# A change to a kernel

A Trainium2 kernel in raw Bass. Each change is traced through the code before it is run; then its result is given, and at the end why.

## The inputs

From the reference program:

~~~python
D_MODEL = 1024
BATCH = 1
SEQ = 1024
DEPTH = 1
D_MIX = D_MODEL
RWKV_HEADS = 8
RWKV_HEAD_DIM = 64
D_RWKV = RWKV_HEADS * RWKV_HEAD_DIM
DECAY_RANK = 64
ICLR_RANK = 64
GATE_RANK = 128
D_SHIFT = 3 * D_RWKV + DECAY_RANK + ICLR_RANK + GATE_RANK
S5_GROUP_CH = 16
D_S5 = D_MIX - D_RWKV
S5_GROUPS = D_S5 // S5_GROUP_CH
S5_STATE = 64
D_IN = D_SHIFT + D_S5
N_MEM = 256
XATTN_HEADS = 4
XATTN_HEAD_DIM = D_MODEL // XATTN_HEADS
N_EXPERT_GROUPS = 4
EXPERTS_PER_GROUP = 8
N_EXPERTS = N_EXPERT_GROUPS * EXPERTS_PER_GROUP
EXPERT_TOP_K = 2
D_EXPERT = 512
MOE_BLOCK = 128
RMS_EPS = 1e-6
GN_EPS = 64e-5
L2_EPS = 1e-12
kernel_name = "hybrid_rwkv7_s5_memxattn_hiermoe"
~~~

The reference program's inputs, by name, type and shape:

~~~text
x: float32 [1, 1024, 1024]
mem: float32 [1, 256, 1024]
norm_mix_w: float32 [1, 1024]
w_in: float32 [1, 1024, 2304]
mu_shift: float32 [1, 1792]
w0: float32 [1, 512]
w_decay_up: float32 [1, 64, 512]
a0: float32 [1, 512]
w_iclr_up: float32 [1, 64, 512]
w_gate_up: float32 [1, 128, 512]
k_k: float32 [1, 512]
k_a: float32 [1, 512]
r_k: float32 [1, 8, 64]
ln_x_w: float32 [1, 512]
ln_x_b: float32 [1, 512]
s5_lam_re: float32 [1, 32, 64]
s5_lam_im: float32 [1, 32, 64]
s5_log_dt: float32 [1, 32]
s5_b_re: float32 [1, 32, 64, 16]
s5_b_im: float32 [1, 32, 64, 16]
s5_c_re: float32 [1, 32, 16, 64]
s5_c_im: float32 [1, 32, 16, 64]
s5_d: float32 [1, 32, 16]
w_glu: float32 [1, 512, 512]
b_glu: float32 [1, 512]
w_mix_out: float32 [1, 1024, 1024]
norm_xattn_w: float32 [1, 1024]
norm_mem_w: float32 [1, 1024]
w_q: float32 [1, 1024, 1024]
w_k: float32 [1, 1024, 1024]
w_v: float32 [1, 1024, 1024]
w_o: float32 [1, 1024, 1024]
norm_moe_w: float32 [1, 1024]
w_router_group: float32 [1, 1024, 4]
b_router_group: float32 [1, 4]
w_router_expert: float32 [1, 4, 1024, 8]
b_router_expert: float32 [1, 4, 8]
w_exp_gate: float32 [1, 32, 1024, 512]
w_exp_up: float32 [1, 32, 1024, 512]
w_exp_down: float32 [1, 32, 512, 1024]
norm_final_w: float32 [1024]
~~~

## The kernel

This version passes the check below. Parts that the changes do not touch are left out, as marked.

~~~python
from contextlib import ExitStack
import concourse.bass as bass
import numpy as np
from concourse import mybir
F32 = mybir.dt.float32
I32 = mybir.dt.int32
U32 = mybir.dt.uint32
ALU = mybir.AluOpType
ACT = mybir.ActivationFunctionType
AX_X = mybir.AxisListType.X
ds = bass.ds
P = 128
D = 1024
T = 1024
KT = D // P
TT = T // P
HEADS, HD = 8, 64
J = HEADS * HD // P
CH = 64
NC = T // CH
N_SHIFT = 14
GROUPS, GC, NS = 32, 16, 64
PAIRS = GROUPS // 2
# ... lines 24 to 27 left out
NE, NG, EPG = 32, 4, 8
FE = 512
OVER = 2 * T // P - 1
SLOTS = (NE + OVER) * P
# ... lines 32 to 42 left out
def program(nc, I, out, stop=99):
    ctx = ExitStack()
    with ctx:
# ... lines 46 to 48 left out
        def sem(name):
            if name not in sems:
                sems[name] = ctx.enter_context(nc.semaphore(name))
# ... lines 52 to 58 stand in the diff
        }
        def once(event):
            return next((name, events.index(event) + 1) for name, events in ONCE.items() if event in events)
        def reach(event):
            return sem(once(event)[0]), 1
        def reached(event):
            return sem(once(event)[0]), once(event)[1]
        arena = sb("arena", [P, 50 * 1024])
        def unit(a, n=1):
            return arena[:, a * 1024:(a + n) * 1024]
        ident = sb("ident", [P, P])
# ... lines 70 to 81 left out
        banks = [ctx.enter_context(nc.psum_tensor(f"bank{i}", [P, 512], F32)) for i in range(8)]
# ... lines 83 to 92 left out
        X = unit(8, 8).rearrange("p (i d) -> p i d", i=TT)
# ... lines 94 to 97 left out
        junk = unit(16)
        zeros = unit(17)
        SHIFTED = [12, 13] + [4 * kind + j for j in range(J) for kind in range(3)]
        ss = small[:, 0:8]
# ... lines 102 to 113 left out
        Vt = unit(4, 4).rearrange("p (i c) -> p i c", i=TT)
        Gt = unit(0, 4).rearrange("p (i c) -> p i c", i=TT)
        rks = sb("rks", [P, TT, HEADS])
        Yt = unit(16, 4).rearrange("p (i c) -> p i c", i=TT)
        def half(u, i):
            return unit(u + i // 2)[:, 512 * (i % 2):512 * (i % 2) + 512]
        jx = lambda v: v.rearrange("p (j x) -> p j x", j=J)
        ARc = [jx(half(42, i)) for i in range(4)]
        BKz = [unit(44 + s).rearrange("p (h x) -> p h x", h=HEADS) for s in range(2)]
        BKc = [jx(half(20, i)) for i in range(2)]
        BKT = [jx(half(46, i)) for i in range(4)]
        UV = [half(48, i).rearrange("p (h v) -> p h v", h=HEADS) for i in range(2)]
        V0 = [half(49, i).rearrange("p (h v) -> p h v", h=HEADS) for i in range(2)]
        PM = [unit(8 + i).rearrange("p (h x) -> p h x", h=HEADS) for i in range(4)]
        TTbd = [jx(half(12, i)) for i in range(4)]
        LTbd = [jx(half(15, i)) for i in range(2)]
# ... lines 130 to 136 stand in the diff
        PIECES = {(0, 1): (0, 0), (1, 0): (0, 1), (1, 1): (0, 2), (2, 0): (0, 3),
                  (2, 1): (1, 0), (3, 1): (1, 1), (4, 1): (1, 2), (5, 0): (1, 3)}
        def pairs(eng, pair):
            pair(eng, -1, 1, True, False)
            with eng.Fori(0, 3) as i:
                pair(eng, i * 2, 0, True, True)
# ... lines 143 to 149 stand in the diff
        Xg = unit(35, 4).rearrange("p (g c) -> p g c", g=GROUPS)
        Toe = unit(12, 4).rearrange("p (g x) -> p g x", g=GROUPS)
# ... lines 152 to 187 left out
        wmix = unit(8, 8).rearrange("p (k n) -> p k n", k=KT)
        tokring = [unit(16 + s).rearrange("p (k t) -> p k t", k=KT) for s in range(2)]
# ... lines 190 to 222 left out
        s8 = [unit(46)[:, 896 + 8 * i:904 + 8 * i] for i in range(14)]
        gates = sb("gates", [P, 16])
        ints = sb("ints", [P, 48], I32)
        slots_i = ints[:, 0:16]
# ... lines 227 to 233 left out
        d_y = nc.dram_tensor("d_y", (SLOTS, D), F32).ap()
# ... lines 235 to 256 left out
        def _(pool):
# ... lines 258 to 273 left out
            pool.nop().then_inc(*reach("consts_a"))
# ... lines 275 to 280 left out
            for h in (0, 64):
# ... lines 282 to 285 left out
                for lv in range(6):
                    m = 1 << lv
                    v = lmask[h:h + 64, lv, :].rearrange("p (b x) -> p b x", x=2 * m)
                    step(pool.memset(v[:, :, 0:m], 1.0))
# ... lines 290 to 295 stand in the diff
            pool.dma_start(d_w2, w2all).then_inc(sem("s5_stored"), 16)
            pool.wait_ge(*reached("trig_ready"))
# ... lines 298 to 302 left out
            for event, unit_ in (("reset_a", resets[0]), ("reset_b", resets[J - 1])):
                if event == "reset_a":
                    pool.wait_ge(sem("s5_stored"), 64)
                else:
                    pool.wait_ge(sem("elem_done"), J - 1)
                step(pool.memset(unit_, 1.0))
                step(pool.memset(unit_.rearrange("p (c x) -> p c x", x=CH)[:, :, 0:1], 0.0))
                pool.sem_inc(*reach(event))
            pool.wait_ge(sem("pt_ready"), 2 + 14)
            step(pool.memset(unit(44, 2), 0.0))
            pool.wait_ge(sem("elem_done"), J)
            for v in (unit(14)[:, 0:512], unit(49)[0:64, :]):
                step(pool.memset(v, 0.0))
# ... lines 316 to 321 stand in the diff
            for v, pat, base in ((io32, [[1, NE]], 0), (io4b, [[1, NG]], 8), (io8b, [[1, EPG]], 16), (io128, [[P, NE]], 0),
                                 (ioM, [[P, 7]], P), (ioO, [[1, OVER]], 0)):
                step(pool.iota(v, pat, base=base, channel_multiplier=0, allow_small_or_imprecise_dtypes=True))
            step(pool.iota(tokid, [[P, TT]], base=0, channel_multiplier=1))
            step(pool.memset(zint, 0))
# ... lines 327 to 334 stand in the diff
            pool.wait_ge(sem("xn_stored0"), 16 + 64)
            pool.wait_ge(sem("xn_stored1"), 16 + 64)
            def gather_block(s, n, ns, lead):
                idx_loaded, xb_loaded = (sem("idx_loaded0"), sem("xb_loaded0")) if s == 0 else (sem("idx_loaded1"), sem("xb_loaded1"))
                pool.wait_ge(sem("xT_ps"), n * 2 + 2 * lead)
                pool.dma_start(idx[s], d_slot[ds(n * P, P), :]).then_inc(idx_loaded, 16)
# ... lines 341 to 343 left out
            with pool.Fori(0, NE // 2) as bb:
# ... lines 345 to 351 left out
            pool.wait_ge(sem("y_stored0"), n_over * 16 + (16 + 16 * (NE // 2)))
            pool.sem_inc(sem("pool_waits"), 1)
            pool.wait_ge(sem("y_stored1"), 16 + 16 * (NE // 2))
# ... lines 355 to 361 left out
        def _(sp):
            for q in range(2):
                sp.dma_start(X[:, 4 * q:4 * q + 4, :], I["x"][0].rearrange("(i p) d -> p i d", p=P)[:, 4 * q:4 * q + 4, :]).then_inc(sem(f"x_loaded{q}"), 16)
            sp.wait_ge(*reached("consts_a"))
            for name, (a, k) in ROWS.items():
                src = I[name][0]
                if name == "r_k":
                    src = src.rearrange("(j h) c -> j (h c)", j=J)
                elif name.startswith("s5_lam"):
                    src = src.rearrange("(q h) c -> q (h c)", q=PAIRS)
                else:
                    src = src.rearrange("(k p) -> k p", p=P)
                sp.dma_start(prow[a:a + k, :], src).then_inc(sem("params_loaded"), 16)
            sp.dma_start(ldt, I["s5_log_dt"][0].rearrange("(q h) -> q h", q=PAIRS)).then_inc(sem("s5_loaded"), 16)
            for a, n in enumerate(("re", "im")):
                sp.dma_start(Braw[a], I["s5_b_" + n][0].rearrange("(q h) n i -> (h n) q i", h=2)).then_inc(sem("s5_loaded"), 16)
# ... lines 378 to 385 stand in the diff
                sp.wait_ge(sem("z_done"), pos * 2 + 2)
                sp.dma_start(wring[s], w_in[:, :, ds(column, P)]).then_inc(sem("win_loaded0") if s == 0 else sem("win_loaded1"), 16)
            with sp.Fori(0, 2) as i:
# ... lines 389 to 392 left out
            with sp.Fori(0, J // 2) as jj:
# ... lines 394 to 396 left out
            sp.dma_start(wgu[:, :], I["w_gate_up"][0]).then_inc(sem("wgu_loaded"), 16)
            sp.wait_ge(*reached("bd_zero"))
            sp.wait_ge(sem("tokens_evac"), 2 * TT)
            def stage(p, par):
                for h in range(2):
# ... lines 402 to 405 left out
                    for q in range(2):
                        sp.dma_start(BKz[h][64 * q:64 * q + 64, q:HEADS:2, :],
                                     BK[64 * q:64 * q + 64, :, ds(c, 1), :].rearrange("p j o x -> p j (o x)")).then_inc(loaded, 16)
                    sp.dma_start(BKc[h], BK[:, :, ds(c, 1), :].rearrange("p j o x -> p j (o x)")).then_inc(loaded, 16)
                    sp.dma_start(ARc[2 * par + h], AR[:, :, ds(c, 1), :].rearrange("p j o x -> p j (o x)")).then_inc(loaded, 16)
            def stage_values(p):
                for h in range(2):
                    loaded = sem("uv_loaded0") if h == 0 else sem("uv_loaded1")
                    sp.wait_ge(sem("y_ps"), p * 2 + (h + 3))
                    for v in (UV, V0):
                        sp.dma_start(v[h][64:128, :, :], Vt[64 * h:64 * h + 64, ds(p, 1), :].rearrange("p o (h v) -> p (o h) v", h=HEADS)
# ... lines 417 to 423 left out
            sp.wait_ge(sem("ops_loaded0"), 64 * (NC // 2))
            sp.wait_ge(sem("ops_loaded1"), 64 * (NC // 2))
            sp.wait_ge(sem("s5_stored"), 64)
            sp.wait_ge(sem("u_stored"), 16)
# ... lines 428 to 441 stand in the diff
            sp.dma_start(wmix[:, 0:4, :], wm[:, 0:4, :]).then_inc(sem("wmix_loaded"), 16)
# ... lines 443 to 447 left out
            xrows = I["x"][0].rearrange("(i p) d -> p i d", p=P)
            sp.wait_ge(sem("z_stored"), 16 * TAU)
            sp.dma_start(zT, d_z.rearrange("(j p) a c -> p j (a c)", p=P)).then_inc(sem("zT_loaded"), 16)
            sp.dma_start(wmix[:, 4:8, :], wm[:, 4:8, :]).then_inc(sem("wmix_loaded"), 16)
            sp.wait_ge(*reached("gn_done"))
            sp.dma_start(Xr, xrows).then_inc(sem("xr_loaded"), 16)
            sp.wait_ge(sem("ymix_rwkv"), TT)
# ... lines 455 to 469 stand in the diff
            sp.dma_start(wvo[:, 0:4, :], wv[:, 0:4, :]).then_inc(sem("wv_loaded"), 16)
            with sp.Fori(0, KT // 2 - 1) as mm:
                for s in range(2):
                    sp.wait_ge(sem("k_ps"), mm * 2 + (s + 3))
                    sp.dma_start(wkr[s], wk[:, :, ds(mm * 256 + (2 + s) * P, P)]).then_inc(sem("wk_loaded0") if s == 0 else sem("wk_loaded1"), 16)
            sp.dma_start(wvo[:, 4:8, :], wv[:, 4:8, :]).then_inc(sem("wv_loaded"), 16)
            sp.wait_ge(sem("v_ps"), 4)
            sp.dma_start(wvo, I["w_o"][0].rearrange("(k p) n -> p k n", p=P)).then_inc(sem("wo_loaded"), 16)
            def load_expert(s, e, n, lead):
# ... lines 479 to 481 left out
                sp.dma_start(WG[s], I["w_exp_gate"][0, ds(e, 1)].rearrange("o (p k) n -> p (o k) n", p=P)).then_inc(g, 16)
                if lead:
                    sp.wait_ge(sem("up_ps"), n + lead)
                sp.dma_start(WU[s], I["w_exp_up"][0, ds(e, 1)].rearrange("o (p k) n -> p (o k) n", p=P)).then_inc(u, 16)
                if lead:
                    sp.wait_ge(sem("dn_ps"), n * 2 + 2 * lead)
                sp.dma_start(WD[s], I["w_exp_down"][0, ds(e, 1)].rearrange("o (p k) n -> p (o k) n", p=P)).then_inc(d, 16)
            sp.dma_start(wrt[:, :, 0:NG], I["w_router_group"][0].rearrange("(k p) g -> p k g", p=P)).then_inc(sem("router_loaded"), 16)
            for g in range(NG):
                sp.dma_start(wrt[:, :, NG + EPG * g:NG + EPG * g + EPG], I["w_router_expert"][0, g].rearrange("(k p) e -> p k e", p=P)).then_inc(sem("router_loaded"), 16)
            sp.dma_start(brt[:, 0:NG], I["b_router_group"].to_broadcast((P, NG))).then_inc(sem("router_loaded"), 16)
            sp.dma_start(brt[:, NG:NG + NE], I["b_router_expert"].rearrange("a g e -> a (g e)").to_broadcast((P, NE))).then_inc(sem("router_loaded"), 16)
            sp.dma_start(gainp, I["norm_moe_w"][0].rearrange("(p k) -> p k", p=P)).then_inc(sem("router_loaded"), 16)
# ... lines 495 to 504 left out
            sp.wait_ge(*reached("slots_ready"))
# ... lines 506 to 511 left out
            sp.wait_ge(sem("dn_ps"), n_over * 2 + (4 + 2 * NE))
# ... lines 513 to 530 left out
        def _(pe):
# ... lines 532 to 632 left out
                    pe.wait_ge(sem("Y_ready"), c + 2)
# ... lines 634 to 641 left out
                    pe.wait_ge(sem("TS_ready"), p * 12 + (11 + h))
# ... lines 643 to 670 left out
                    pe.wait_ge(sem("TS_ready"), n * 12 + (h - 1))
# ... lines 672 to 674 left out
            def pair_pe(pe, p, par, prep, state):
# ... lines 676 to 679 left out
                for lv in range(6):
                    for gap in range(2):
                        for h in range(2 if prep and lv else 0):
                            if gap == 0:
                                pe.wait_ge(sem("TS_ready"), n * 12 + (2 * lv - 1 + h))
# ... lines 685 to 713 left out
            pe.wait_ge(*reached("sprev_ready"))
            pe.wait_ge(sem("e_evac"), 8)
            for q4 in range(4):
                for h in range(2):
# ... lines 718 to 720 left out
                    for x in range(4):
                        q = 4 * q4 + x
                        o = banks[n % 4][:, x * P:(x + 1) * P]
                        r = slice(64 * h, 64 * h + 64)
                        pe.matmul(o, Toe[:, 2 * q + h, :], Xg[:, 2 * q + h, :], start=True, stop=False)
# ... lines 726 to 731 stand in the diff
            for m4 in range(4):
                for h in range(2):
                    n = 2 * m4 + h
                    if n >= 4:
                        pe.wait_ge(sem("glu_evac"), n - 3)
                    for k in range(4):
# ... lines 738 to 764 stand in the diff
            pe.sem_inc(sem("k_ps"), 2)
            pe.wait_ge(sem("hT_ready"), 4 + 2 * 10)
            pe.wait_ge(sem("mix_added"), 4 + 2 * TT)
            with pe.Fori(0, KT // 2) as mm:
# ... lines 769 to 896 left out
            pe.wait_ge(*reached("slots_ready"))
            n_over = pe.value_load(nover_i[0:1, :], min_val=0, max_val=OVER)
            with pe.Fori(0, OVER) as o:
                with pe.If(o < n_over):
                    n, ns = o + NE, o + NE // 2
                    tokens_pe(0, n, ns)
                    gate_pe(0, n, ns)
                    up_pe(0, n, ns)
# ... lines 905 to 916 stand in the diff
            with act.Fori(0, tiles // 2) as i:
                for s in range(2):
                    if stored:
                        act.wait_ge(sem("xn_stored0") if s == 0 else sem("xn_stored1"), i * 16 + 16)
                    scale_act(act, src, base, i * 2 + s, s)
                    if with_tile is not None:
                        with_tile(i * 2 + s, s)
        def scale_act(act, src, base, i, s):
            act.wait_ge(sem("xs_free"), i + (base + 1))
            act.activation(xs[s], src[:, ds(i, 1), :].rearrange("p o (k d) -> p (o k) d", k=KT),
                           ACT.Copy, scale=rstd[:, ds(i, 1)]).then_inc(sem("xs_ready"), 1)
        @block.scalar
# ... lines 929 to 937 stand in the diff
            act.activation(a5["rho"], a5["are"], ACT.Exp)
            act.activation(a5["r8"], a5["are"], ACT.Exp, scale=float(TAU))
            act.activation(a5["sn"], a5["rr"], ACT.Sin)
            act.activation(a5["cs"], a5["ra"], ACT.Sin).then_inc(*reach("s5_trig"))
            act.wait_ge(*reached("c_ps"))
            act.wait_ge(sem("s5_loaded"), 96)
            for a in range(2):
                for h in range(2):
                    for r in range(4):
                        act.activation(Cst[a][64 * h:64 * h + 64, 4 * r:4 * r + 4, :],
                                       banks[5 + a][0:64, r * P:(r + 1) * P].rearrange("n (q h o) -> n h q o", h=2, o=GC)[:, h, :, :],
                                       ACT.Copy).then_inc(sem("c_evac"), 1)
            act.sem_inc(sem("z_evac"), 4)
            def u_act(j):
                for h in range(2):
                    act.wait_ge(sem("z_done"), 4 + 2 * j + h + 1)
                    act.activation(uT[:, j, :].rearrange("p (a c) -> p a c", a=TAU)[:, :, 64 * h:64 * h + 64],
                                   banks[2 * (j % 2) + h][:, :].rearrange("p (c a) -> p a c", a=TAU), ACT.Copy).then_inc(sem("z_evac"), 1)
            def tile_act(pos):
                s = pos % 2
                act.wait_ge(sem("pt_ready"), pos - 4 + 1)
                for h in range(2):
                    act.wait_ge(sem("z_done"), 4 + 2 * pos + h + 1)
                    act.activation(zbuf[s][:, 1 + 512 * h:513 + 512 * h], banks[2 * s + h][:, :], ACT.Copy).then_inc(sem("z_evac"), 1)
            for j in range(4):
                u_act(j)
            for n in range(8):
                act.wait_ge(sem("w1_ps"), n + 1)
                act.activation(W1[n // 4][:, 4 * (n % 4):4 * (n % 4) + 4, :].rearrange("p q x -> p (q x)"), banks[4 + n % 2][:, :], ACT.Copy).then_inc(sem("w1_evac"), 1)
            tile_act(4)
            tile_act(5)
            for n in range(8):
                act.wait_ge(sem("kk_ps"), n + 1)
                q4, h = n // 2, n % 2
                act.activation(KK[:, 8 * q4 + h:8 * q4 + 8:2, :], banks[6 + h][0:16, :].rearrange("p (q x) -> p q x", q=4), ACT.Copy).then_inc(sem("kk_evac"), 1)
# ... lines 973 to 977 left out
            act.activation(small[:, 63:64], small[:, 8:9], ACT.Copy).then_inc(*reach("dwda_ready"))
# ... lines 979 to 1004 left out
            for i in range(TT):
                b = 2 * (i % 2)
                act.wait_ge(sem("tok_ps"), i + 1)
                act.activation(Vt[:, i, :], banks[b][:, :], ACT.Copy).then_inc(sem("tokens_evac"), 1)
                act.activation(Gt[:, i, :], banks[b + 1][:, :], ACT.Copy).then_inc(sem("tokens_evac"), 1)
            act.wait_ge(*reached("rks_ps"))
            act.activation(rks.rearrange("p i h -> p (i h)"), banks[4][:, 0:64], ACT.Copy).then_inc(*reach("rks_ready"))
            act.sem_inc(sem("Y_ready"), 2)
# ... lines 1013 to 1018 left out
            def pair_act(act, p, par, prep, state):
                n, np_ = p + 1, 1 - par
                for h in range(2 if prep else 0):
                    q, c = 2 * np_ + h, n * 2 + h
                    act.wait_ge(sem("PM_ready"), c * 2 + 4)
                    diag(LTbd[h], lambda a: PM[q][0:64, a:HEADS:2, 0:64], sem("LTbd_ready"))
# ... lines 1025 to 1027 left out
                    diag(TTbd[q], lambda a: TS[h][64 * a:64 * a + 64, 1, :, :], sem("TS_ready"))
                for lv in range(6):
                    for gap in range(2):
                        for h in range(2 if prep and lv else 0):
# ... lines 1032 to 1034 left out
                            else:
                                act.wait_ge(sem("TS_new"), n * 12 + (2 * lv + 1 + h))
                                diag(TTbd[2 * np_ + h], lambda a: TS[h][64 * a:64 * a + 64, 1, :, :], sem("TS_ready"))
                        if state and (lv, gap) in PIECES:
                            h, piece = PIECES[lv, gap]
                            c = p * 2 + h
                            if piece == 1:
                                act.wait_ge(sem("U_ps"), c + 1)
                                for q in range(2):
                                    act.activation(UV[h][0:64, q:HEADS:2, :], jx(banks[5][64 * q:64 * q + 64, 0:256]), ACT.Copy).then_inc(sem("U_ready"), 1)
                            elif piece == 3:
                                act.wait_ge(sem("y_ps"), c + 5)
                                act.activation(Yt[64 * h:64 * h + 64, ds(p, 1), :].rearrange("p o c -> p (o c)"),
                                               banks[7][64:128, :], ACT.Copy).then_inc(sem("Y_ready"), 1)
            pairs(act, pair_act)
# ... lines 1050 to 1073 stand in the diff
            norm_act(act, Xm, junk2, 8, 2, 2)
            def keys_act(i, s):
                act.wait_ge(sem("k_ps"), i + 3)
                act.activation(kT[:, ds(i, 1), :].rearrange("p o m -> p (o m)"), banks[s][:, 0:MEM], ACT.Copy).then_inc(sem("kT_ready"), 1)
            norm_act(act, Xr, junk2, 10, TT, 3, halves=sem("mix_added"), with_tile=keys_act)
            def queries_act(t, s):
                for h in range(2):
                    act.wait_ge(sem("q_ps"), t * 2 + (h + 1))
                    act.activation(qr[s][:, 4 * h:4 * h + 4, :].rearrange("p k t -> p (k t)"), banks[h][:, :], ACT.Copy).then_inc(sem("qr_ready"), 1)
            def attend_act(t, s, last):
                act.wait_ge(sem("smx_ready"), t + 1)
                for h in range(XH):
                    act.activation(pr_[:, h, :], banks[2 + h // 2][:, (h % 2) * MEM:(h % 2 + 1) * MEM], ACT.Exp, bias=smx[s][:, h:h + 1],
                                   scale=1.0 / 16.0, accum_out=ssum[s][:, h:h + 1]).then_inc(sem("exp_done"), 1)
# ... lines 1088 to 1090 left out
                for i in range(2):
                    act.activation(pT[:, i, :, :].rearrange("p h t -> p (h t)"), banks[4 + i][:, :], ACT.Copy).then_inc(sem("pT_ready"), 1)
                act.wait_ge(sem("o_ps"), t + 1)
                for h in range(2):
                    act.activation(oR[s][:, 4 * h:4 * h + 4, :].rearrange("p k t -> p (k t)"), banks[6 + h][:, :], ACT.Copy).then_inc(sem("o_ready"), 1)
# ... lines 1096 to 1102 left out
            norm_act(act, Xr, unit(17), 18, TT, 4, stored=True, halves=sem("x_attn"))
            act.wait_ge(*reached("l1_ready"))
            act.activation(e8[0][:, :, 0:NG], e8[0][:, :, 0:NG], ACT.Exp).then_inc(*reach("exp_l1"))
            act.wait_ge(*reached("dv_ready"))
            act.activation(s8[6], s8[6], ACT.Exp).then_inc(*reach("exp_dv"))
            act.wait_ge(*reached("slots_ready"))
# ... lines 1109 to 1121 left out
            def down_act(s, n, ns):
                stored = sem("y_stored0") if s == 0 else sem("y_stored1")
# ... lines 1124 to 1145 left out
                act.activation(unit(16), Xr[:, ds(i, 1), :].rearrange("p o d -> p (o d)"), ACT.Square, accum_out=ss[:, ds(i, 1)]).then_inc(sem("ss_ready"), 1)
# ... lines 1147 to 1150 left out
            dve.wait_ge(sem("ss_ready"), base + tiles)
# ... lines 1152 to 1165 left out
        def _(dve):
# ... lines 1167 to 1172 left out
            def tt(o, a, b, op):
                dve.tensor_tensor(o, a, b, op)
                dve.drain()
            def tsc(o, a, s1, s2, o1, o2=None):
                if o2 is None:
                    dve.tensor_scalar(o, a, s1, None, o1)
                else:
                    dve.tensor_scalar(o, a, s1, s2, o1, o2)
                dve.drain()
# ... lines 1182 to 1306 left out
            dve.wait_ge(sem("y_zeroed"), 16)
# ... lines 1308 to 1351 left out
            def prepare_dve(n, par, h, first):
# ... lines 1353 to 1359 left out
                    dve.wait_ge(sem("TS_ready"), n * 12 + (h - 1))
# ... lines 1361 to 1368 left out
                dve.tensor_tensor(v, v, heads(eye[:, :], 2 * J), ALU.add).then_inc(sem("TS_new"), 1)
            def pair_dve(dve, p, par, prep, state):
# ... lines 1371 to 1374 left out
                for lv in range(6):
                    for gap in range(2):
                        if gap == 1:
                            dve.drain()
                        for h in range(2 if prep and lv else 0):
                            if gap == 0:
                                dve.wait_ge(sem("X_ps"), n * 10 + (2 * lv - 1 + h))
                                dve.tensor_tensor(Xst[h], jx(LB[h][:, 0:256]), heads(lmask[:, lv, :], J), ALU.mult).then_inc(sem("Xst_ready"), 1)
# ... lines 1383 to 1387 left out
                        if state and (lv, gap) in PIECES:
# ... lines 1389 to 1395 left out
                            elif piece == 2:
# ... lines 1397 to 1399 left out
                                for r, x in diagonal:
                                    dve.tensor_tensor(Ztmp[r, :, :], Zbd[r, :, x], jx(banks[5][r, :])[:, :, x], ALU.add)
                                dve.drain()
                                for r, x in diagonal:
                                    g = gcol[r, ds(c, 1), :].rearrange("p o j -> p (o j)").rearrange("p (j o) -> p j o", o=1)
                                    m = dve.tensor_tensor(Zbd[r, :, x], Ztmp[r, :, :], g.to_broadcast((64, J, 64)), ALU.mult)
                                m.then_inc(sem("Z_ready"), 1)
# ... lines 1407 to 1412 stand in the diff
            dve.memset(Rtab.rearrange("p (q c) -> p q c", q=PAIRS)[:, :, 0:1], 0.0)
            dve.wait_ge(sem("e_evac"), 8)
# ... lines 1415 to 1420 stand in the diff
            tg1 = [v.rearrange("p (q c) -> p q c", q=PAIRS)[:, :, 0:SC - 1] for v in (*trig, *zst, *Sprev, *E5)]
            sh = [v.rearrange("p (q c) -> p q c", q=PAIRS) for v in Sprev]
            for o, c in enumerate((ALU.subtract, ALU.add)):
# ... lines 1424 to 1427 left out
                m = dve.tensor_tensor(sh[o][:, :, 1:SC], tg1[6], tg1[7], c)
# ... lines 1429 to 1457 stand in the diff
            for n in range(8):
# ... lines 1459 to 1462 left out
                o = ymixT[:, 4 + m4, :].rearrange("p (c a) -> p a c", a=TAU)[:, 4 * h:4 * h + 4, :]
                dve.tensor_tensor(o, sglu[:, 512 * (n % 2):512 * (n % 2) + 512].rearrange("p (a c) -> p a c", a=4),
                                  zT[:, m4, 512 * h:512 * h + 512].rearrange("p (a c) -> p a c", a=4), ALU.mult).then_inc(sem("ymix_s5"), 1)
            dve.sem_inc(sem("mix_added"), 4)
            dve.wait_ge(sem("xr_loaded"), 16)
            def mix_dve(ii):
                for s in range(2):
                    for h in range(2):
                        dve.wait_ge(sem("mix_ps"), ii * 4 + (4 + 2 * s + h + 1))
# ... lines 1472 to 1484 left out
            def attend_dve(t, s):
# ... lines 1486 to 1493 left out
                dve.tensor_tensor(pr_, pr_, ssum[s].rearrange("p (h o) -> p h o", o=1).to_broadcast((P, XH, MEM)), ALU.mult).then_inc(sem("p_ready"), 1)
# ... lines 1495 to 1522 left out
            dve.tensor_tensor(e8[0][:, :, 0:NG], l1, c3(m1, NG), ALU.subtract).then_inc(*reach("l1_ready"))
# ... lines 1524 to 1532 left out
            dve.tensor_tensor(s8[6], v1, v0, ALU.subtract).then_inc(*reach("dv_ready"))
# ... lines 1534 to 1550 left out
            dve.tensor_tensor(c32[0], MA[:, TT - 1, :], MS[:, TT - 1, :], ALU.add).then_inc(*reach("marks_ready"))
# ... lines 1552 to 1555 left out
            dve.tensor_tensor_scan(c32[2], ones[:, 0:NE], c32[1], 0.0, ALU.mult, ALU.add)
            dve.drain()
            tt(c32[3], c32[2], c32[1], ALU.subtract)
            dve.scalar_tensor_tensor(c32[4], c32[3], float(P), io128, ALU.mult, ALU.subtract)
            dve.drain()
            tsc(c32[4], c32[4], float(NE * P - P), None, ALU.add)
            tt(RK, banks[1][:, 0:256].rearrange("p (i e) -> p i e", i=TT), b3(io128, NE), ALU.add)
            tsc(RT, banks[1][:, 0:256].rearrange("p (i e) -> p i e", i=TT), float(P), None, ALU.is_ge)
            tt(RT, RT, b3(c32[4], NE), ALU.mult)
            tt(RK, RK, RT, ALU.add)
# ... lines 1566 to 1572 stand in the diff
            tsc(e8[4].rearrange("p i e -> p (i e)")[:, 0:OVER], e8[4].rearrange("p i e -> p (i e)")[:, 0:OVER], float(NE - 1), None, ALU.min)
            dve.tensor_copy(eid_i, e8[4].rearrange("p i e -> p (i e)")[:, 0:OVER])
            dve.tensor_copy(nover_i, c32[2][:, NE - 1:NE])
            dve.drain()
            dve.tensor_copy(eid_i[:, 0:1], eid_i[:, 0:1]).then_inc(*reach("slots_ready"))
# ... lines 1578 to 1582 left out
            def tokens_dve(s, n, lead):
                dve.wait_ge(sem("up_ps"), n + lead)
                for q in range(2):
                    dve.wait_ge(sem("xT_ps"), n * 2 + (4 + q + 1))
                    dve.tensor_tensor(xbT[s][:, 4 * q:4 * q + 4, :], banks[q][:, :].rearrange("p (k t) -> p k t", k=4),
                                      gp[:, 4 * q:4 * q + 4, :].to_broadcast((P, 4, P)), ALU.mult).then_inc(sem("xbT_ready"), 1)
# ... lines 1589 to 1616 left out
            dve.wait_ge(sem("ss_ready"), 26 + TT)
# ... lines 1618 to 1639 left out
~~~

## The check

Each version is built for the chip and then run in the instruction-level simulator with its race detector on. The run must end, and the outputs must be finite and agree with the reference within bounds. A version can fail by a data race, a semaphore race, a deadlock, NaN or inf, wrong values, a read of memory that it has not written, or a refusal by the build. The simulator fills memory that was never written with NaN and refuses most reads of bytes that still belong to an earlier tile.

## Change 1, to the kernel above

~~~diff
--- before.py
+++ after.py
@@ -52,7 +52,7 @@
             return sems[name]
         ONCE = {
             "dve_marks": ["rkc_ready", "ldrow_ready", "s5_angle", "w2_ready", "v1_ready", "trig_ready", "kk_ready", "bd_zero2", "states_done",
-                          "sprev_ready", "gn_centred", "gn_var", "gn_done", "l1_ready", "dv_ready", "marks_ready", "slots_ready"],
+                          "gn_centred", "gn_var", "sprev_ready", "gn_done", "l1_ready", "dv_ready", "marks_ready", "slots_a", "slots_ready"],
             "act_marks": ["pcol_ready", "s5_dt", "s5_trig", "dwda_ready", "rks_ready", "gn_sq", "gn_std", "exp_l1", "exp_dv"],
             "pe_marks": ["pcol_ps", "dt_ps", "c_ps", "rks_ps", "logits_ps", "ranks_ps"],
             "pool_marks": ["consts_a", "consts_b", "reset_a", "reset_b", "bd_zero", "toe_zero", "router_consts"],
@@ -130,7 +130,7 @@
         Xbd = [jx(half(22, i)) for i in range(2)]
         TS = [half(23, i).rearrange("p (a j x) -> p a j x", a=2, j=J) for i in range(2)]
         Xst = [jx(unit(24)[:, 256 * i:256 * i + 256]) for i in range(2)]
-        Qst = jx(unit(24)[:, 512:768])
+        Qst = jx(unit(14)[:, 512:768])
         Zbd = jx(unit(14)[:, 0:512])
         Ztmp = jx(unit(14)[:, 768:1024])
         LB = [banks[2], banks[6]]
@@ -143,7 +143,7 @@
                 pair(eng, i * 2 + 1, 1, True, True)
             pair(eng, 6, 0, True, True)
             pair(eng, 7, 1, False, True)
-        gtmp = unit(42, 4)
+        gtmp = unit(12, 4)
         lnwb = unit(24)
         gstat = unit(25)[:, 0:192].rearrange("p (a g) -> p a g", a=3)
         ymixT = unit(26, 8).rearrange("p (k t) -> p k t", k=KT)
@@ -290,6 +290,8 @@
                     keep(v, ALU.is_ge, -m, [[-2 * m, 32 // m], [0, 2 * m]], 1)
                     keep(v, ALU.is_ge, 2 * m - 1, [[2 * m, 32 // m], [0, 2 * m]], -1)
             pool.nop().then_inc(*reach("consts_b"))
+            pool.dma_start(d_y[NE * P:SLOTS, :].rearrange("(b p) d -> p b d", p=P),
+                         zeros.rearrange("p (o d) -> p o d", o=1).to_broadcast((P, OVER, D))).then_inc(sem("y_zeroed"), 16)
             pool.wait_ge(sem("w1_evac"), 8)
             pool.dma_start(d_w1, unit(26, 4)).then_inc(sem("s5_stored"), 16)
             pool.wait_ge(*reached("w2_ready"))
@@ -316,6 +318,7 @@
             pool.sem_inc(*reach("bd_zero"))
             pool.wait_ge(sem("Y_ready"), 2 + NC)
             pool.wait_ge(*reached("states_done"))
+            pool.wait_ge(*reached("gn_var"))
             step(pool.memset(Toe, 0.0))
             pool.sem_inc(*reach("toe_zero"))
             pool.wait_ge(sem("x_attn"), 4 + 2 * TT)
@@ -327,8 +330,10 @@
             pool.sem_inc(*reach("router_consts"))
             pool.dma_start(d_slot.rearrange("(p b) o -> p (b o)", p=P), zint).then_inc(sem("slot_zero"), 16)
             pool.wait_ge(sem("slot_zero"), 16)
-            pool.wait_ge(*reached("slots_ready"))
+            pool.wait_ge(*reached("slots_a"))
             for k in range(2 * TT):
+                if k == TT:
+                    pool.wait_ge(*reached("slots_ready"))
                 pool.indirect_dma_start(d_slot, bass.IndirectOffsetOnAxis(ap=slots_i[:, k:k + 1], axis=0),
                                         tokid[:, k % TT:k % TT + 1], None).then_inc(sem("slot_written"), 16)
             pool.wait_ge(sem("slot_written"), 16 * 2 * TT)
@@ -378,8 +383,6 @@
                 sp.dma_start(Craw[a], I["s5_c_" + n][0].rearrange("(r g) o n -> (g o) r n", r=4)).then_inc(sem("s5_loaded"), 16)
             with nc.allow_non_contiguous_dma(reason="512 skip weights, once"):
                 sp.dma_start(s5d, I["s5_d"][0].rearrange("g i -> i g")).then_inc(sem("s5_loaded"), 16)
-            sp.dma_start(d_y[NE * P:SLOTS, :].rearrange("(b p) d -> p b d", p=P),
-                         zeros.rearrange("p (o d) -> p o d", o=1).to_broadcast((P, OVER, D))).then_inc(sem("y_zeroed"), 16)
             sp.dma_start(wdi[0:64, :], I["w_decay_up"][0]).then_inc(sem("lora_loaded"), 16)
             sp.dma_start(wdi[64:128, :], I["w_iclr_up"][0]).then_inc(sem("lora_loaded"), 16)
             def load_tile(pos, s, column):
@@ -428,14 +431,15 @@
             sp.dma_start(unit(26, 4), d_w1).then_inc(sem("w1_loaded"), 16)
             for a in range(TAU):
                 sp.dma_start(Xg[GC * a:GC * a + GC, :, :], d_u[:, a, :].rearrange("(g i) c -> i g c", i=GC)).then_inc(sem("xg_loaded"), 16)
+            sp.wait_ge(sem("TS_ready"), 6 * NC)
+            sp.dma_start(lnwb[:, 0:512], I["ln_x_w"].to_broadcast((P, 512))).then_inc(sem("ln_loaded"), 16)
+            sp.dma_start(lnwb[:, 512:1024], I["ln_x_b"].to_broadcast((P, 512))).then_inc(sem("ln_loaded"), 16)
             sp.dma_start(w2all, d_w2).then_inc(sem("w2_loaded"), 16)
             sp.wait_ge(sem("Y_ready"), 2 + NC)
             sp.dma_start(unit(42, 4), d_trig).then_inc(sem("trig_loaded"), 16)
             sp.wait_ge(*reached("toe_zero"))
             for a in range(TAU):
                 sp.dma_start(Toe[GC * a:GC * a + GC, :, GC * a:P], d_kk.rearrange("p (g x) -> p g x", g=GROUPS)[:, :, 0:P - GC * a]).then_inc(sem("toe_loaded"), 16)
-            sp.dma_start(lnwb[:, 0:512], I["ln_x_w"].to_broadcast((P, 512))).then_inc(sem("ln_loaded"), 16)
-            sp.dma_start(lnwb[:, 512:1024], I["ln_x_b"].to_broadcast((P, 512))).then_inc(sem("ln_loaded"), 16)
             sp.wait_ge(*reached("sprev_ready"))
             sp.dma_start(wglu, I["w_glu"][0].rearrange("(k p) m -> p k m", p=P)).then_inc(sem("wglu_loaded"), 16)
             wm = I["w_mix_out"][0].rearrange("(k p) n -> p k n", p=P)
@@ -455,15 +459,15 @@
             sp.wait_ge(sem("ymix_s5"), 8)
             sp.wait_ge(sem("z_stored"), 16 * TAU)
             sp.dma_start(Xm, I["mem"][0].rearrange("(i p) d -> p i d", p=P)).then_inc(sem("xm_loaded"), 16)
-            with sp.Fori(0, TT // 2) as ii:
+            with sp.Fori(0, TT // 2 - 1) as ii:
                 for s in range(2):
                     sp.wait_ge(sem("mix_ps"), ii * 4 + (2 * s + 2))
-                    sp.dma_start(tokring[s], ymixT[:, :, ds(ii * 256 + s * 128, P)]).then_inc(sem("tok0_loaded") if s == 0 else sem("tok1_loaded"), 16)
+                    sp.dma_start(tokring[s], ymixT[:, :, ds(ii * 256 + (256 + s * 128), P)]).then_inc(sem("tok0_loaded") if s == 0 else sem("tok1_loaded"), 16)
             wk = I["w_k"][0].rearrange("(k p) n -> p k n", p=P)
             for s in range(2):
                 sp.dma_start(wkr[s], wk[:, :, s * P:(s + 1) * P]).then_inc(sem("wk_loaded0") if s == 0 else sem("wk_loaded1"), 16)
-            sp.wait_ge(sem("tok0_loaded"), 8 * TT)
-            sp.wait_ge(sem("tok1_loaded"), 8 * TT)
+            sp.wait_ge(sem("tok0_loaded"), 8 * TT - 16)
+            sp.wait_ge(sem("tok1_loaded"), 8 * TT - 16)
             sp.dma_start(wq, I["w_q"][0].rearrange("(k p) n -> p k n", p=P)).then_inc(sem("wq_loaded"), 16)
             sp.wait_ge(sem("mix_ps"), 4 + 2 * TT)
             wv = I["w_v"][0].rearrange("(k p) n -> p k n", p=P)
@@ -726,6 +730,13 @@
                         pe.matmul(o, W2[0][r, q, GC:GC + P], Sprev[0].rearrange("p (q c) -> p q c", q=PAIRS)[r, q, :], start=False, stop=False)
                         m = pe.matmul(o, W2[1][r, q, GC:GC + P], Sprev[1].rearrange("p (q c) -> p q c", q=PAIRS)[r, q, :], start=False, stop=True)
                     m.then_inc(sem("y5_ps"), 1)
+            pe.wait_ge(*reached("gn_done"))
+            for i in range(TT):
+                if i >= 2:
+                    pe.wait_ge(sem("ymix_rwkv"), i - 1)
+                for j in range(J):
+                    m = pe.transpose(banks[4 + i % 2][:, j * P:(j + 1) * P], Yt[:, i, j * P:(j + 1) * P], ident[:, :])
+                m.then_inc(sem("ymixT_ps"), 1)
             pe.wait_ge(sem("wglu_loaded"), 16)
             pe.wait_ge(sem("zT_loaded"), 16)
             pe.wait_ge(sem("gelu_done"), 8)
@@ -738,27 +749,23 @@
                         m = pe.matmul(banks[n % 4][:, :], wglu[:, k, m4 * P:(m4 + 1) * P], zT[:, k, 512 * h:512 * h + 512],
                                       start=(k == 0), stop=(k == 3))
                     m.then_inc(sem("glu_ps"), 1)
-            pe.wait_ge(*reached("gn_done"))
-            for i in range(TT):
-                if i >= 2:
-                    pe.wait_ge(sem("ymix_rwkv"), i - 1)
-                for j in range(J):
-                    m = pe.transpose(banks[4 + i % 2][:, j * P:(j + 1) * P], Yt[:, i, j * P:(j + 1) * P], ident[:, :])
-                m.then_inc(sem("ymixT_ps"), 1)
             pe.sem_inc(sem("mix_ps"), 4)
             pe.wait_ge(sem("wmix_loaded"), 32)
             pe.wait_ge(sem("glu_evac"), 8)
             pe.wait_ge(sem("ymix_rwkv"), TT)
-            def mix_pe(ii):
+            pe.wait_ge(sem("ymix_s5"), 8)
+            def mix_pe(ii, first=False):
                 for s in range(2):
-                    pe.wait_ge(sem("tok0_loaded") if s == 0 else sem("tok1_loaded"), ii * 16 + 16)
+                    if not first:
+                        pe.wait_ge(sem("tok0_loaded") if s == 0 else sem("tok1_loaded"), ii * 16)
                     pe.wait_ge(sem("mix_added"), ii * 4 + (2 * s + 2))
+                    rows = ymixT[:, :, s * P:(s + 1) * P] if first else tokring[s]
                     for h in range(2):
                         for k in range(KT):
-                            m = pe.matmul(banks[2 * s + h][:, :], tokring[s][:, k, :], wmix[:, k, 512 * h:512 * h + 512],
+                            m = pe.matmul(banks[2 * s + h][:, :], rows[:, k, :], wmix[:, k, 512 * h:512 * h + 512],
                                           start=(k == 0), stop=(k == KT - 1))
                         m.then_inc(sem("mix_ps"), 1)
-            mix_pe(0)
+            mix_pe(0, first=True)
             norm_pe(pe, 8, 2)
             with pe.Fori(0, TT // 2 - 1) as ii:
                 mix_pe(ii + 1)
@@ -905,12 +912,16 @@
                     hidden_pe(n)
                     down_pe(0, n, ns)
                 pe.nop()
-        def norm_act(act, src, junk, base, tiles, use, stored=False, halves=None, with_tile=None):
-            with act.Fori(0, tiles) as i:
-                if halves is not None:
-                    act.wait_ge(halves, i * 2 + 6)
-                act.activation(junk, src[:, ds(i, 1), :].rearrange("p o d -> p (o d)"), ACT.Square, accum_out=ss[:, ds(i, 1)]).then_inc(sem("ss_ready"), 1)
-                act.drain()
+        def norm_act(act, src, junk, base, tiles, use, stored=False, halves=None, loads=None, with_tile=None):
+            parts = 2 if loads is not None else 1
+            for part in range(parts):
+                if loads is not None:
+                    act.wait_ge(loads[part], 16)
+                with act.Fori(part * tiles // parts, (part + 1) * tiles // parts) as i:
+                    if halves is not None:
+                        act.wait_ge(halves, i * 2 + 6)
+                    act.activation(junk, src[:, ds(i, 1), :].rearrange("p o d -> p (o d)"), ACT.Square, accum_out=ss[:, ds(i, 1)]).then_inc(sem("ss_ready"), 1)
+                    act.drain()
             act.wait_ge(sem("ms_ready"), use)
             act.activation(rstd[:, 0:tiles], rstd[:, 0:tiles], ACT.Sqrt).then_inc(sem("rms_ready"), 1)
             act.wait_ge(sem("rstd_ready"), use)
@@ -929,9 +940,7 @@
         def _(act):
             act.wait_ge(*reached("pcol_ps"))
             act.activation(pcol[:, :], banks[7][:, 0:NROWS], ACT.Copy).then_inc(*reach("pcol_ready"))
-            act.wait_ge(sem("x_loaded0"), 16)
-            act.wait_ge(sem("x_loaded1"), 16)
-            norm_act(act, X, junk, 0, TT, 1)
+            norm_act(act, X, junk, 0, TT, 1, loads=[sem("x_loaded0"), sem("x_loaded1")])
             act.wait_ge(*reached("dt_ps"))
             act.activation(a5["dt"], banks[4][:, 0:16], ACT.Exp).then_inc(*reach("s5_dt"))
             act.wait_ge(*reached("s5_angle"))
@@ -1050,24 +1059,23 @@
             for n in range(8):
                 act.wait_ge(sem("e_ps"), n + 1)
                 act.activation(E5[n % 2][:, 512 * (n // 2):512 * (n // 2) + 512], banks[n % 4][:, :], ACT.Copy).then_inc(sem("e_evac"), 1)
+            act.wait_ge(*reached("gn_centred"))
+            act.activation(gtmp, unit(16, 4), ACT.Square).then_inc(*reach("gn_sq"))
+            act.wait_ge(*reached("gn_var"))
+            act.activation(gstat[:, 1, :], gstat[:, 1, :], ACT.Sqrt).then_inc(*reach("gn_std"))
             for n in range(8):
                 act.wait_ge(sem("y5_ps"), n + 1)
                 q4, h = n // 2, n % 2
                 act.activation(y5.rearrange("p (g c) -> p g c", g=GROUPS)[:, 8 * q4 + h:8 * q4 + 8:2, :],
                                banks[n % 4][:, :].rearrange("p (q c) -> p q c", q=4), ACT.Gelu_apprx_tanh).then_inc(sem("gelu_done"), 1)
-                if n == 3:
-                    act.wait_ge(*reached("gn_centred"))
-                    act.activation(gtmp, unit(16, 4), ACT.Square).then_inc(*reach("gn_sq"))
-            act.wait_ge(*reached("gn_var"))
-            act.activation(gstat[:, 1, :], gstat[:, 1, :], ACT.Sqrt).then_inc(*reach("gn_std"))
+            for i in range(TT):
+                act.wait_ge(sem("ymixT_ps"), i + 1)
+                act.activation(ymixT[:, 0:4, i * P:(i + 1) * P], banks[4 + i % 2][:, :].rearrange("p (k t) -> p k t", k=4), ACT.Copy).then_inc(sem("ymix_rwkv"), 1)
             for n in range(8):
                 act.wait_ge(sem("glu_ps"), n + 1)
                 if n >= 2:
                     act.wait_ge(sem("ymix_s5"), n - 1)
                 act.activation(sglu[:, 512 * (n % 2):512 * (n % 2) + 512], banks[n % 4][:, :], ACT.Sigmoid, bias=col("b_glu", n // 2)).then_inc(sem("glu_evac"), 1)
-            for i in range(TT):
-                act.wait_ge(sem("ymixT_ps"), i + 1)
-                act.activation(ymixT[:, 0:4, i * P:(i + 1) * P], banks[4 + i % 2][:, :].rearrange("p (k t) -> p k t", k=4), ACT.Copy).then_inc(sem("ymix_rwkv"), 1)
             act.sem_inc(sem("kT_ready"), 2)
             act.sem_inc(sem("qr_ready"), 2)
             act.wait_ge(sem("xm_loaded"), 16)
@@ -1407,6 +1415,20 @@
                 dve.drain()
             pairs(dve, pair_dve)
             dve.sem_inc(*reach("states_done"))
+            act_y = unit(16, 4)
+            Y3 = act_y.rearrange("p (g x) -> p g x", x=HD)
+            bc = lambda v: v.rearrange("p (g o) -> p g o", o=1).to_broadcast((P, TT * HEADS, HD))
+            dve.wait_ge(sem("Y_ready"), 2 + NC)
+            dve.tensor_reduce(gstat[:, 0, :], Y3, AX_X, ALU.add)
+            dve.drain()
+            tsc(gstat[:, 0, :], gstat[:, 0, :], 1.0 / HD, None, ALU.mult)
+            dve.tensor_tensor(Y3, Y3, bc(gstat[:, 0, :]), ALU.subtract).then_inc(*reach("gn_centred"))
+            dve.wait_ge(*reached("rks_ready"))
+            Vg = unit(4, 4).rearrange("p (g x) -> p g x", x=HD)
+            tt(Vg, Vg, bc(rks.rearrange("p i h -> p (i h)")), ALU.mult)
+            ln = lambda a: lnwb[:, 512 * a:512 * a + 512].rearrange("p (o c) -> p o c", o=1).to_broadcast((P, TT, 512))
+            dve.wait_ge(sem("ln_loaded"), 32)
+            tt(Vt, Vt, ln(1), ALU.add)
             dve.wait_ge(sem("xg_loaded"), 16 * TAU)
             dve.tensor_copy(Rtab.rearrange("p (q c) -> p q c", q=PAIRS), q_(A["r8"], SC))
             dve.drain()
@@ -1415,6 +1437,10 @@
             dve.wait_ge(sem("trig_loaded"), 16)
             z4 = [zst[0], zst[1], rot[0], rot[1]]
             cmul((E5[0], E5[1]), (trig[0], trig[1]), (E5[0], E5[1]), z4, conj=True)
+            dve.wait_ge(*reached("gn_sq"))
+            dve.tensor_reduce(gstat[:, 1, :], gtmp.rearrange("p (g x) -> p g x", x=HD), AX_X, ALU.add)
+            dve.drain()
+            dve.tensor_scalar(gstat[:, 1, :], gstat[:, 1, :], 1.0 / HD, 64e-5, ALU.mult, ALU.add).then_inc(*reach("gn_var"))
             for a in range(2):
                 dve.tensor_tensor_scan(zst[a], Rtab, E5[a], 0.0, ALU.mult, ALU.add)
             dve.drain()
@@ -1429,29 +1455,11 @@
                 if o == 1:
                     m.then_inc(*reach("sprev_ready"))
                 dve.drain()
-            act_y = unit(16, 4)
-            Y3 = act_y.rearrange("p (g x) -> p g x", x=HD)
-            bc = lambda v: v.rearrange("p (g o) -> p g o", o=1).to_broadcast((P, TT * HEADS, HD))
-            dve.wait_ge(sem("Y_ready"), 2 + NC)
-            dve.tensor_reduce(gstat[:, 0, :], Y3, AX_X, ALU.add)
-            dve.drain()
-            tsc(gstat[:, 0, :], gstat[:, 0, :], 1.0 / HD, None, ALU.mult)
-            dve.tensor_tensor(Y3, Y3, bc(gstat[:, 0, :]), ALU.subtract).then_inc(*reach("gn_centred"))
-            dve.wait_ge(*reached("rks_ready"))
-            Vg = unit(4, 4).rearrange("p (g x) -> p g x", x=HD)
-            tt(Vg, Vg, bc(rks.rearrange("p i h -> p (i h)")), ALU.mult)
-            dve.wait_ge(*reached("gn_sq"))
-            dve.tensor_reduce(gstat[:, 1, :], gtmp.rearrange("p (g x) -> p g x", x=HD), AX_X, ALU.add)
-            dve.drain()
-            dve.tensor_scalar(gstat[:, 1, :], gstat[:, 1, :], 1.0 / HD, 64e-5, ALU.mult, ALU.add).then_inc(*reach("gn_var"))
             dve.wait_ge(*reached("gn_std"))
             dve.reciprocal(gstat[:, 2, :], gstat[:, 1, :])
             dve.drain()
             tt(Y3, Y3, bc(gstat[:, 2, :]), ALU.mult)
-            ln = lambda a: lnwb[:, 512 * a:512 * a + 512].rearrange("p (o c) -> p o c", o=1).to_broadcast((P, TT, 512))
-            dve.wait_ge(sem("ln_loaded"), 32)
             tt(Yt, Yt, ln(0), ALU.mult)
-            tt(Yt, Yt, ln(1), ALU.add)
             tt(Yt, Yt, Vt, ALU.add)
             dve.tensor_tensor(Yt, Yt, Gt, ALU.mult).then_inc(*reach("gn_done"))
             dve.drain()
@@ -1566,7 +1574,9 @@
             for a in range(2):
                 tt(RT, RK, O2[a], ALU.mult)
                 red(s8[9 + a], RT, ALU.add)
-                dve.tensor_copy(slots_i[:, 8 * a:8 * a + 8], s8[9 + a])
+                m = dve.tensor_copy(slots_i[:, 8 * a:8 * a + 8], s8[9 + a])
+                if a == 0:
+                    m.then_inc(*reach("slots_a"))
             tt(cmpo, c32[2].rearrange("p (o e) -> p o e", o=1).to_broadcast((P, OVER, NE)),
                ioO.rearrange("p (b o) -> p b o", o=1).to_broadcast((P, OVER, NE)), ALU.is_le)
             red(e8[4].rearrange("p i e -> p (i e)")[:, 0:OVER], cmpo, ALU.add)
~~~

### Trace

1. The diff, hunk by hunk.
   - `ONCE`: `sprev_ready` moves behind `gn_var`; `slots_a` is added.
   - `Qst` moves from unit 24 to unit 14 columns 512:768. `gtmp` moves from units 42-45 to 12-15.
   - Pool: the `d_y` zeroing DMA arrives, `y_zeroed` +16. A wait on `gn_var` precedes the `Toe` memset. The scatter waits on `slots_a`, then on `slots_ready` at k = 8.
   - SP: the zeroing DMA leaves. The `lnwb` loads move up behind `TS_ready` >= 6*NC. The `tokring` loop runs 3 trips, with columns offset by 256. The final waits become 8*TT-16.
   - PE: the `Yt` transposes (banks 4, 5) go before the GLU. `mix_pe(0, first=True)` reads `ymixT` directly, and the token waits become `ii * 16`.
   - ACT: `norm_act` is split by load; `gn_sq`/`gn_std` go before the gelu; the `ymixT` evacuation goes before the sigmoid.
   - DVE: group-norm statistics move before the S5 scan, the bias is folded into `Vt`, and `slots_a` is signalled.

2. Does the mark order match the code? DVE now issues `states_done`, `gn_centred`, `gn_var`, `sprev_ready`, `gn_done`, later `marks_ready`, `slots_a` (a == 0), `slots_ready`. This is the list order. ACT keeps `gn_sq`, then `gn_std`. Closed.

3. `Qst` at unit 14 [512:768] sits between `Zbd` (0:512) and `Ztmp` (768:1024), disjoint. Its writer is left out.

4. `gtmp` at units 12-15 overlays `TTbd`, `Zbd`, `Ztmp`, `LTbd` and `Toe`. ACT writes it after `e_ps` 8, hence after PE's pair work, and after `gn_centred`, hence after DVE's. Pool's `Toe` memset waits for `gn_var`, which DVE signals after reducing `gtmp`. Closed by `pool.wait_ge(*reached("gn_var"))`.

5. Is there a cycle in the group norm? DVE: `gn_centred`, `ln_loaded`, `e_evac`, `trig_loaded`, cmul, `gn_sq`, `gn_var`, scan, `sprev_ready`. ACT: `e_evac`, then `gn_sq`, then `gn_std`, then gelu. SP issues `lnwb` and trig before it waits on `toe_zero`. The printed lines show no cycle. PE's waits ahead of the E matmuls are left out.

6. `lnwb` covers unit 24, where `Xst` lives. `TS_ready` gets 2 + 2*5 = 12 per prepared pair, and 8 pairs give 96 = 6*16. The last increment follows `TS_new`, which follows PE's read of `Xst`. The wait covers both `h`. Closed.

7. The arithmetic: old (Y*r*w + b + V*rks)*G; new Y*r*w + (V*rks + b), times G. Equal. DVE saw `Y_ready` 18, so the staging DMAs out of `Vt` that feed those values are done.

8. `y_zeroed`: Pool issues it after `consts_a` and `consts_b`; the memset of `zeros` itself is left out, but SP's old issue relied on `consts_a`. DVE still waits for 16. The scatter for k < 8 reads `slots_i` columns 0-7, which are complete at `slots_a`; DVE then writes 8-15. Closed.

9. Transposes before the GLU: banks 4 and 5 against y5/GLU banks 0-3. PE waits for `gn_done` and `ymix_rwkv` i-1, and ACT evacuates after its eight gelus. No cycle. `ymixT[:, 0:4]` (units 26-29) is now written before `z_stored` is implied; where `y5` lies is left out, so nothing is concluded.

10. `norm_act` split: ranges 0-4 and 4-8, each after its own load; `ss_ready` still totals 8. Closed.

11. Token ring, columns first. Load ii now carries columns 256*(ii+1) + 128*s, for mix ii+1. Three trips cover columns 256..1023, and mix 0 reads 0..255 from `ymixT`. Mix n waits for 16*n, which is loads 0..n-1. The final wait of 48 = 3*16. Counts and bounds agree.

12. Is the slot free when reloaded? `mix_ps` begins with `pe.sem_inc(sem("mix_ps"), 4)` and gains 1 per h. Mix n, half s, is complete at 4 + 4n + 2s + 2. The wait stayed `sp.wait_ge(sem("mix_ps"), ii * 4 + (2 * s + 2))`.
    - Before the change, load ii replaced the data of mix ii-1, complete at 4ii + 2s + 2. That is exactly the wait.
    - Now load ii replaces load ii-1, whose reader is mix ii, complete at 4ii + 2s + 6. The wait is 4 short.

13. By hand, s = 0:
    - Load 0 waits for 2, which is met by the `sem_inc` of 4, and fills unit 16 with columns 256:384.
    - Load 1 waits for 6, the end of mix 0 s=0, which reads `ymixT` and not the ring. Load 1 writes columns 512:640 to unit 16.
    - Mix 1 s=0 reads unit 16 for columns 256:384 and ends only at 10. Before it, PE runs mix 0 s=1 and `norm_pe(pe, 8, 2)`, and waits for `mix_added` 6.
    - Last trip, load 2 waits for 10, the end of mix 1; its slot's reader, mix 2, ends at 14. Same shortfall.
    - s = 1 gives 8 against 12 at ii = 1.

14. Could another line order load 1 behind mix 1? Within this SP loop there is only the `mix_ps` wait. PE's `tok0_loaded` wait orders PE behind a load, not the next load behind PE. SP also does not wait for load 0's completion before issuing load 1, since mix 0 no longer waits on `tok0_loaded`. The Trainium skill's page "DMA: Bandwidth & Descriptors" says two DMAs on one queue are not ordered in their writes; only the completion semaphore orders them. So both writes to unit 16 are unordered, and load 1's write is unordered with mix 1's read.

15. Side effect on the semaphore: loads 0 and 1 can be in flight together on `tok0_loaded`, and mix 1's wait for 16 can be filled partly by load 1. That same page warns of this. It is a semaphore race as well, from the same missing order.

16. Effect on values: load 1 is normally issued well before mix 1, so the ring would hold tile 4 when tile 2 is due. Wrong values would follow if the run went that far.

17. Weighing: the short `mix_ps` wait is certain on every schedule. Its first appearance is load 1 writing `tokring[0]` with nothing ordering it against load 0's write or mix 1's reads. The semaphore race shares that place, but PE's wait on it comes later; wrong values come later still. The hidden position of `y5` is only a possibility. The forecast is a data race on `tokring`.

Verdict before the run: it fails with a data race (chance of passing: 4 in 100).

### Result

The version failed with a data race.

~~~text
RaceCondition: Single-core race (core 0)
WRITE(arena) without proper synchronization with prior op WRITE(arena) that updates tok0_loaded to 16, but this WRITE only waited on tok0_loaded >= 0. Both are SDMA packets (numbered per (queue, engine) ring, over the whole run, in the order their producers registered them): prior is packets on HWDGE queue of SP (qSPDynamicHW) engines 0,1,2,3,4,5,6,7,8,9,10,11,12,13,14,15 (#173 on engine 0); current is packets on HWDGE queue of SP (qSPDynamicHW) engines 0,1,2,3,4,5,6,7,8,9,10,11,12,13,14,15 (#175 on engine 0): same ring (engine 0), but no packet from #173 up to (not including) #175 carries DMB [cut]
Prior Instruction I-869 :  SP DMACopy out=[dt.float32@arena_set+16384:[[51200, 128], [128, 8], [1, 128]]] in=[dt.float32@arena_set:R[SP_tmp_867][[51200, 128], [1024, 8], [1, 128]]] queue=qSPDynamicHW mode=Copy oob_is_err=True cce_op=AluOpType.bypass single_packet=False ant_dge_precooked=False  update:S[tok0_loaded]+=16
Current Instruction I-869 :  SP DMACopy out=[dt.float32@arena_set+16384:[[51200, 128], [128, 8], [1, 128]]] in=[dt.float32@arena_set:R[SP_tmp_867][[51200, 128], [1024, 8], [1, 128]]] queue=qSPDynamicHW mode=Copy oob_is_err=True cce_op=AluOpType.bypass single_packet=False ant_dge_precooked=False  update:S[tok0_loaded]+=16
~~~

## Trying a fix

Steps 12 to 14 found it: both instructions in the message are I-869, trips 0 and 1 of `tokring[0]` (offset 16384, unit 16), with `tok0_loaded` awaited only at >= 0. A repair must make each load await its own slot's previous reader, four `mix_ps` counts later. The message is cut after "DMB".

~~~diff
--- before.py
+++ after.py
@@ -462,5 +462,5 @@
             with sp.Fori(0, TT // 2 - 1) as ii:
                 for s in range(2):
-                    sp.wait_ge(sem("mix_ps"), ii * 4 + (2 * s + 2))
+                    sp.wait_ge(sem("mix_ps"), ii * 4 + (2 * s + 6))
                     sp.dma_start(tokring[s], ymixT[:, :, ds(ii * 256 + (256 + s * 128), P)]).then_inc(sem("tok0_loaded") if s == 0 else sem("tok1_loaded"), 16)
             wk = I["w_k"][0].rearrange("(k p) n -> p k n", p=P)
~~~

Load 1 now waits for 10 + 2s, the end of mix 1, which itself awaited load 0; load 2 waits for 14 + 2s. Load 0 waits for mix 0, which needs no ring load, so no cycle appears. The last threshold is 16, as in the passing kernel, so later loads keep their ordering. `y5` against `ymixT` came earlier in the run without a report. The left-out users of later buffers and the `slots_a` scatter remain the risk, judged small. Chance of passing: 87 in 100.

The patched version passed the check.

The run confirms that four more counts close the race; it was not run on a chip. The patch cures the fault but orders more than needed. "Each load await its own slot's previous reader" is false for load 0, since mix 0 reads `ymixT`, not the ring. The first load into each slot now waits for the same half of mix 0, so the overlap of those two is given up. Issuing both first loads ahead of the loop, and keeping the raised waits for the later ones, would keep it.

## Why change 1 failed

The deciding rule is the one in the Trainium skill's page "DMA: Bandwidth & Descriptors": a second write to the same bytes needs a wait that follows from the first DMA's completion, since sharing a queue does not order them. Before the change, every mix waited on its token load, and each reload waited for the mix that had read its slot. That one chain ordered write after write as well as write after read. A chip could be harmed too: load 1 may overwrite tile 2 before mix 1 reads it (not run).

The trace in hindsight. The forecast was right. Step 12 decided it with "The wait is 4 short", and step 14 reached the exact pair reported. Steps 5, 6 and 7 rested partly on left-out PE lines, step 8 on the unseen memset of `zeros`, and steps 3 and 9 left the `Qst` writer and the place of `y5` open. The patched version keeps those edits and passes, which settles them for the simulator only. The semaphore race of step 15 and the wrong tile of step 16 share the cause. The patched version lacks both.

To carry over. When a ring's first use is bypassed so that its loads shift by one iteration, recompute each reload's wait against the last reader of the data that it overwrites, and check that the wait also follows the completion of the previous load into the slot, through that reader or otherwise.
